# A change to a kernel

A Trainium2 kernel in raw Bass. Each change is traced through the code before it is run; then its result is given, and at the end why.

## The inputs

From the reference program:

~~~python
D_MODEL = 1024
BATCH = 1
SEQ = 1024
DEPTH = 1
GRID_W = 64
CTX_LEN = 256
MLA_HEADS = 8
QK_NOPE = 64
QK_ROPE = 32
V_HEAD = 64
Q_LORA = 384
KV_LORA = 256
Q_BLOCK = 128
ROPE_THETA = 10000.0
MLA_SCALE = (QK_NOPE + QK_ROPE) ** -0.5
M_HEADS = 4
M_DQK = 64
M_DV = 128
CHUNK = 128
N_EXPERTS = 32
TOP_K = 4
D_FF = 1024
SWIGLU_LIMIT = 7.0
SWIGLU_ALPHA = 1.702
MOE_BLOCK = 128
EPS = 1e-6
MLA_WIDTH = MLA_HEADS * V_HEAD
MLSTM_WIDTH = M_HEADS * M_DV
MIX_WIDTH = MLA_WIDTH + MLSTM_WIDTH
IN_SPLITS = (Q_LORA, KV_LORA, QK_ROPE, M_HEADS * M_DQK, M_HEADS * M_DQK, MLSTM_WIDTH, MLSTM_WIDTH, 4 * M_HEADS)
IN_WIDTH = sum(IN_SPLITS)
kernel_name = "hybrid_mla_mlstm_moe_dit_block"
_drawn_inputs = setup_inputs
def setup_inputs(seed: int = 0) -> dict:
    key = jax.random.key(seed)
    ks = jax.random.split(key, 24)
    L, D = DEPTH, D_MODEL
    nrm = lambda k, shape, scale: jax.random.normal(k, shape, jnp.float32) * scale
    gain = lambda k, shape: 1.0 + nrm(k, shape, 0.05)
    b_gates = (nrm(ks[9], (L, 4, M_HEADS), 0.3) + jnp.array([0.0, 3.0, 0.0, 3.0], jnp.float32)[None, :, None]).reshape(L, 4 * M_HEADS)
    return {
        "x": nrm(ks[0], (BATCH, SEQ, D), 1.0),
        "c": nrm(ks[1], (BATCH, D), 1.0),
        "ctx": nrm(ks[2], (BATCH, CTX_LEN, D), 1.0),
        "c_ctx": nrm(ks[3], (D,), 1.0),
        "w_mod": nrm(ks[4], (L, D, 6 * D), D ** -0.5),
        "b_mod": nrm(ks[5], (L, 6 * D), 0.01),
        "norm1_g": gain(ks[6], (L, D)),
        "w_in": nrm(ks[7], (L, D, IN_WIDTH), D ** -0.5),
        "b_gates": b_gates,
        "q_norm_g": gain(ks[8], (L, Q_LORA)),
        "w_uq": nrm(ks[10], (L, Q_LORA, MLA_HEADS * (QK_NOPE + QK_ROPE)), Q_LORA ** -0.5),
        "kv_norm_g": gain(ks[11], (L, KV_LORA)),
        "w_ukv": nrm(ks[12], (L, KV_LORA, MLA_HEADS * (QK_NOPE + V_HEAD)), KV_LORA ** -0.5),
        "m_norm_g": gain(ks[13], (L, MLSTM_WIDTH)),
        "w_out": nrm(ks[14], (L, MIX_WIDTH, D), MIX_WIDTH ** -0.5),
        "norm2_g": gain(ks[15], (L, D)),
        "router_w": nrm(ks[16], (L, D, N_EXPERTS), D ** -0.5),
        "router_b": nrm(ks[17], (L, N_EXPERTS), 0.01),
        "w_gu": nrm(ks[18], (L, N_EXPERTS, D, 2 * D_FF), D ** -0.5),
        "b_gu": nrm(ks[19], (L, N_EXPERTS, 2 * D_FF), 0.01),
        "w_down": nrm(ks[20], (L, N_EXPERTS, D_FF, D), D_FF ** -0.5),
        "b_down": nrm(ks[21], (L, N_EXPERTS, D), 0.01),
        "final_norm_g": gain(ks[22], (D,)),
    }
def setup_inputs(seed=0):
    import zlib
    import numpy as np
    out = dict(_drawn_inputs(seed))
    spreads = {}
    factors = {'q_norm_g': 6.347, 'router_b': 3.201, 'b_gu': 8.0, 'b_down': 8.0}
    for name, (base, spread) in spreads.items():
        noise = np.random.default_rng([zlib.crc32(name.encode()), seed]).standard_normal(out[name].shape)
        drawn = base * np.exp(spread * noise) if base else spread * noise
        out[name] = __import__('jax').numpy.asarray(drawn.astype(out[name].dtype))
    for name, factor in factors.items():
        out[name] = (out[name] * factor).astype(out[name].dtype)
    return out
~~~

## The kernel

This version passes the check below. Parts that the changes do not touch are left out, as marked.

~~~python
from collections import namedtuple
from contextlib import contextmanager
import numpy as np
import concourse.bass as bass
from concourse import mybir
F32 = mybir.dt.float32
F32R = mybir.dt.float32r
BF16 = mybir.dt.bfloat16
I32 = mybir.dt.int32
U32 = mybir.dt.uint32
ALU = mybir.AluOpType
ACT = mybir.ActivationFunctionType
AX = mybir.AxisListType
P = 128
D = 1024
KD = D // P
SEQ = 1024
CTX = 256
TX = SEQ // P
TC = CTX // P
NT = TC + TX
KEYS = SEQ + CTX
EPS = 1e-6
QL, KVL, NOPE, ROPE, VH, HEADS = 384, 256, 64, 32, 64, 8
MH, MQK, MV = 4, 64, 128
# ... lines 26 to 35 left out
R_N1, R_QN, R_KVN, R_MN = 32, 40, 43, 45
# ... lines 37 to 42 left out
    def sem(name):
        taken.append(nc.alloc_semaphore(f"{phase}_{name}"))
        return taken[-1]
# ... lines 46 to 48 left out
    def __init__(self, eng, sem, start=0):
        self.eng, self.sem, self.start, self.n = eng, sem, start, 0
    def done(self, ins):
        ins.then_inc(self.sem, 1)
        self.n += 1
        self.eng.wait_ge(self.sem, self.start + self.n)
# ... lines 55 to 60 left out
    def at(self, name, shape, dt, offset):
        return self.nc.alloc_sbuf_tensor_at(name, shape, dt, offset=offset)
# ... lines 63 to 69 left out
def phase_modulation(nc, a, m, PS):
    WIDE = 2 * D
    with semaphores(nc, "modulation") as sem:
# ... lines 73 to 95 left out
        with nc.Block() as block:
# ... lines 97 to 118 left out
            def _(dve):
# ... lines 120 to 137 left out
                dve.tensor_tensor(m.w_kv_lo[:, 0, :], m.wKV[:, 0, :], m.w_kv_hi[:, 0, :].bitcast(F32), ALU.subtract).then_inc(m.s_wl0, 1)
# ... lines 139 to 171 left out
            def _(act):
# ... lines 173 to 179 left out
                act.dma_start(m.bgates[:, :], a["b_gates"].to_broadcast([P, 16])).then_inc(s_ld, 16)
# ... lines 181 to 183 left out
                act.activation(cexp[:, :], PS[:, 2, 0:16], ACT.Exp, scale=-1.0).then_inc(s_exp, 1)
# ... lines 185 to 187 left out
                act.activation(st[:, 3:4], st[:, 0:1], ACT.Ln, bias=m.eps[:, 0:1], scale=1.0 / D).then_inc(s_st, 1)
                act.wait_ge(s_st, 2)
                act.activation(st[:, 4:5], st[:, 3:4], ACT.Exp, scale=-0.5).then_inc(s_st, 1)
# ... lines 191 to 193 left out
def phase_projection(nc, a, m, PS):
    ROWS = 64
    QK_, KVK = QL // P, KVL // P
    NA = 2 * MH * MQK
    with semaphores(nc, "projection") as sem:
# ... lines 199 to 204 left out
        s_mu, s_mk, s_mr = sem("later_mod_done"), sem("later_mod_kept"), sem("later_mod_ready")
        s_ms = [sem("later_mod_stored0"), sem("later_mod_stored1")]
        s_wB, s_wO = sem("latent_weights_in"), sem("ogate_weights_in")
        s_wh, s_wl, s_xh, s_xl = sem("mixer_weights_hi"), sem("mixer_weights_lo"), sem("hx_hi_ready"), sem("hx_lo_ready")
        s_oh, s_ol, s_sh, s_sl = sem("ogate_weights_hi"), sem("ogate_weights_lo"), sem("sweep_hx_hi_ready"), sem("sweep_hx_lo_ready")
# ... lines 210 to 219 stand in the diff
        m.s_bc = [sem(f"gate_rows_spread{b}") for b in range(4)]
        o_lat = SB0 + 4608 + 4 * (TX * MH * MV + NT * MH * (MV + 1) + NT * MH * MQK + 2 * SEQ)
        (wm,), end = m.run(o_lat, [("later_wmod", [P, KD, 512], F32)])
        assert end <= m.W
        (xn, bm), end = m.run(SB0 + 4608, [("xn", [P, D], F32), ("later_bmod", [P, TX, P], F32)])
        assert end <= SB0 + 4608 + 4 * TX * MH * MV
        wOh = m.at("w_ogate_hi", [P, KD, 512], F32R, m.wA_at)
        wOl = m.at("w_ogate_lo", [P, KD, 512], F32R, m.W)
        wKVh, wKVl = m.w_kv_hi, m.w_kv_lo
        wVGl = m.at("w_vg_lo", [P, KD, 272], F32R, m.wA_at + 16384)
        wVGh = [m.at("w_vg_hi0", [P, KD // 2, 272], F32R, m.W + 32768), m.at("w_vg_hi1", [P, KD // 2, 272], F32R, o_lat + 16384)]
        assert m.W + 32768 + 4352 <= m.wA_at and o_lat + 16384 + 4352 <= m.W
        xh = [m.at(f"hx_hi{j}", [P, KD, P], F32R, SB0 + 4608 + 8192 + 4096 * j) for j in range(2)]
        xl = m.at("hx_lo", [P, KD, P], F32R, m.R1 + 32768)
        sxh = [m.at(f"sweep_hi{j}", [P, KD, P], F32R, m.wA_at + (25088 if j else 16384)) for j in range(2)]
        sxl = [m.at(f"sweep_lo{j}", [P, KD, P], F32R, m.wA_at + (25088 if j else 16384) + 4096) for j in range(2)]
        QB = (0, 2)
        hx = [m.at(f"hx{t}", [P, KD, P], F32, m.R1 + 4096 * t if t < 8 else m.R1 + 32768 + 4 * KEYS + 4096 * (t - 8)) for t in range(NT)]
        after_hx = m.R1 + 32768 + 4 * KEYS + 8192
# ... lines 239 to 250 left out
        (gg, gab, gln, ra, rwi, rem, rm, mprev, rdec, m.dcol), late_at = m.run(m.wA_at, [
            ("gates", [P, NT, P], F32), ("gab", [P, NT, 8], F32), ("gln", [P, NT, 8], F32),
            ("ra", [ROWS, KEYS], F32), ("rwi", [ROWS, KEYS], F32), ("rem", [ROWS, KEYS], F32),
            ("rm", [ROWS, KEYS], F32), ("mprev", [ROWS, NT + 1], F32), ("rdec", [ROWS, NT], F32), ("dcol", [P, 4, NT], F32)])
        (rws, m.qcol), end = m.run(late_at, [("rws", [ROWS, KEYS], F32), ("qcol", [P, 4, NT, 8], F32)])
# ... lines 256 to 262 left out
        hx_at = [m.R1 + 4096 * t if t < 8 else m.R1 + 32768 + 4 * KEYS + 4096 * (t - 8) for t in range(NT)]
# ... lines 264 to 266 left out
        cq_at = m.W - 4 * (NT * 4 * MH + (KVL // P) * KEYS + (QL // P) * SEQ)
        hx3 = [m.at(f"hx_hi_of3_{e}", [P, KD // 2, P], F32R, cq_at + 4 * (SEQ * e + SEQ // 2)) for e in range(2)]
        def latent_hi(k, lo, hi):
            if k < 6:
                return wLh[:, k, lo:hi]
            if lo == C_Q:
                return q67[:, k - 6, :]
# ... lines 274 to 280 stand in the diff
        for b in range(4):
            (x, y), end = m.run(end, [(f"rowm{b}", [P, MH, P], F32), (f"roww{b}", [P, 2, P], F32)])
            m.rowm.append(x)
            m.roww.append(y)
        assert end <= m.R1 + 5 * 4096
# ... lines 286 to 290 left out
        T = PS[:, 6:8, :].rearrange("p b n -> p (b n)")
        xsrc = a["x"].rearrange("b (t p) d -> (b t) p d", p=P)
        DIRS = ((0, 1), (32, -1))
        ORDER = (list(range(NT)), list(range(TC - 1, -1, -1)) + list(range(NT - 1, TC - 1, -1)))
        G0 = 3
        UB = (4, 5)
        CTX = [(2 * i + d + 1, ORDER[d][i], d) for i in range(TC) for d in range(2)]
        QWS = 3
        def spread(sp, x):
            i, d = TC + (x - 1) // 2, (x - 1) % 2
            t, b = ORDER[d][i], x % 4
            sp.dma_start(m.rowm[b].rearrange("p h n -> p (h n)"), a["rowm"][t:t + 1, d, :].to_broadcast([P, MH * P])).then_inc(m.s_bc[b], 16)
            for e in range(2):
                sp.dma_start(m.roww[b][64 * e:64 * e + 64, :, :].rearrange("p c n -> p (c n)"),
                             a["roww"][t:t + 1, d, e, :].to_broadcast([64, 2 * P])).then_inc(m.s_bc[b], 16)
        m.spread, m.ORDER = spread, ORDER
        with nc.Block() as block:
            @block.gpsimd
            def _(pool):
# ... lines 310 to 316 stand in the diff
                pool.memset(selp[:, :, :], 0.0).then_inc(s_pc, 1)
                pool.wait_ge(s_pc, 1)
                v = selp[:, :, :].rearrange("r (d c) (e n) -> r d (c e) n", d=2, e=2)
                for d in range(2):
# ... lines 321 to 326 stand in the diff
                ins.then_inc(s_cst, 1)
                pool.wait_ge(s_qcd, 2)
                for n, t, d in CTX:
                    if n > 2:
                        pool.wait_ge(s_u, n - 2)
                    w = m.qcol[:, QWS, t, 4 * d:4 * d + 4].rearrange("p (h o) -> p h o", o=1)
                    pool.tensor_tensor(m.kw[d][:, :, :], m.mk[:, t, :].rearrange("p (h n) -> p h n", h=MH),
                                       w.to_broadcast([P, MH, MQK]), ALU.mult).then_inc(s_kw, 1)
            @block.sync
            def _(sp):
# ... lines 337 to 347 left out
                sp.dma_start(xt[TC % 2][:, :], xsrc[0]).then_inc(m.s_x[TC % 2], 16)
# ... lines 349 to 368 left out
                for d in range(2):
                    dst = a["rowm"][:, d, :].rearrange("t (h n) -> h t n", n=P)
                    sp.dma_start(dst, rm[32 * d:32 * d + MH, :].rearrange("h (t n) -> h t n", n=P)).then_inc(s_rows, 16)
                    for e in range(2):
                        dst = a["roww"][:, d, e, :].rearrange("t (c n) -> c t n", n=P)
                        sp.dma_start(dst, rwi[32 * d + e:32 * d + MH:2, :].rearrange("c (t n) -> c t n", n=P)).then_inc(s_rows, 16)
# ... lines 375 to 379 left out
            def _(act):
                chain = Chain(act, s_ca)
                def rstd(ssq, out, n, signal, stats=st):
                    chain.done(act.activation(stats[:, 3:4], ssq, ACT.Ln, bias=m.eps[:, 0:1], scale=1.0 / n))
                    act.activation(out, stats[:, 3:4], ACT.Exp, scale=-0.5).then_inc(signal, 1)
# ... lines 385 to 390 left out
                def hx_copy(t):
                    act.wait_ge(s_xT, t + 1) if t else act.wait_ge(m.s_xT0, 1)
                    sc, sh = (m.s1c, R_CSH1) if t < TC else (m.s1x, R_SH1)
                    for k in range(KD // 2):
                        ins = act.activation(hx[t][:, k, :], T[:, k * P:(k + 1) * P], ACT.Identity,
                                             scale=sc[:, k:k + 1], bias=m.cols[:, sh + k:sh + k + 1])
# ... lines 397 to 403 left out
                def sweep_hi(u):
# ... lines 405 to 410 left out
                    act.activation(sxh[u % 2][:, :, :], hx[u + TC][:, :, :], ACT.Copy).then_inc(s_sh, 1)
# ... lines 412 to 424 left out
                for t in range(NT):
# ... lines 426 to 441 left out
                    if x:
                        act.wait_ge(s_mu, t - TC + 1)
                        act.activation(m.mqT[:, :, (t - TC) * P:(t - TC + 1) * P], PS[:, 5, 0:2 * P].rearrange("p (c n) -> p c n", c=2),
                                       ACT.Copy, scale=MQK ** -0.5).then_inc(s_emq, 1)
                        if t - TC:
                            act.wait_ge(s_mr, t - TC)
                        act.activation(mraw[:, :], PS[:, 5, 2 * P:3 * P], ACT.Copy).then_inc(s_mk, 1)
                for u in range(TX):
# ... lines 450 to 454 left out
                    act.activation(m.og[:, u, :], PS[:, u % 2, :], ACT.Copy).then_inc(s_eo, 1)
# ... lines 456 to 473 left out
                for t in range(NT):
                    x = t >= TC
                    if x:
                        act.wait_ge(s_q, t - TC + 1)
# ... lines 478 to 487 left out
                    if t == 1:
                        act.wait_ge(s_fa, 1)
                        chain.done(act.activation(gln[:, :, :], gab[:, :, :], ACT.Exp, scale=-1.0))
                        act.activation(gln[:, :, :], gln[:, :, :], ACT.Ln, bias=1.0).then_inc(s_fl, 1)
                    if t == 6:
# ... lines 493 to 503 stand in the diff
                dve.memset(m.vaug[:, :, :, MV:MV + 1], 1.0)
                def x_norm(t):
                    dve.wait_ge(s_rstd, t + 1)
                    if t > 1:
                        dve.wait_ge(s_xT, t)
                    dve.tensor_scalar(xn[:, :], xt[t % 2][:, :], st[:, 4:5], None, ALU.mult).then_inc(s_xn, 1)
                def hx_copy(t):
                    dve.wait_ge(s_xT, t + 1) if t else dve.wait_ge(m.s_xT0, 1)
                    sc, sh = (m.s1c, R_CSH1) if t < TC else (m.s1x, R_SH1)
                    for k in range(KD // 2, KD):
                        ins = dve.tensor_scalar(hx[t][:, k, :], T[:, k * P:(k + 1) * P], sc[:, k:k + 1],
                                                m.cols[:, sh + k:sh + k + 1], ALU.mult, ALU.add)
                    ins.then_inc(s_hxd, 1)
                def hx_lo(t):
# ... lines 518 to 520 left out
                    dve.tensor_tensor(xl[:, :, :], hx[t][:, :, :], xh[t % 2][:, :, :].bitcast(F32), ALU.subtract).then_inc(s_xl, 1)
                def sweep_lo(u):
                    dve.wait_ge(s_sh, u + 1)
                    dve.tensor_tensor(sxl[u % 2][:, :, :], hx[u + TC][:, :, :], sxh[u % 2][:, :, :].bitcast(F32), ALU.subtract).then_inc(s_sl, 1)
                dve.sem_inc(s_xn, 1)
                hx_copy(0)
                for k in range(1, KD):
# ... lines 528 to 531 left out
                    dve.tensor_tensor(wKVl[:, k, :], m.wKV[:, k, :], wKVh[:, k, :].bitcast(F32), ALU.subtract).then_inc(s_wl, 1)
# ... lines 533 to 535 left out
                for e in range(2):
                    dve.wait_ge(s_wh, KD + e - 1)
                    dve.tensor_tensor(wVGl[:, 4 * e:4 * e + 4, 256:272], m.wVG[:, 4 * e:4 * e + 4, 256:272],
                                      wVGh[e][:, :, 256:272].bitcast(F32), ALU.subtract).then_inc(s_wl, 1)
                for k in range(KD):
                    dve.wait_ge(s_wh, KD + k + 1)
                    dve.tensor_tensor(wVGl[:, k, 0:256], m.wVG[:, k, 0:256], wVGh[k // 4][:, k % 4, 0:256].bitcast(F32), ALU.subtract).then_inc(s_wl, 1)
                for t in range(NT):
# ... lines 544 to 553 left out
                    else:
                        for c in range(4):
                            dve.wait_ge(s_oh, c + 1)
                            dve.tensor_tensor(wOl[:, 2 * c:2 * c + 2, :], m.wO[:, 2 * c:2 * c + 2, :], wOh[:, 2 * c:2 * c + 2, :].bitcast(F32),
                                              ALU.subtract).then_inc(s_ol, 1)
# ... lines 559 to 566 left out
                for u in range(1, TX):
                    sweep_lo(u)
                gd = Chain(dve, s_gd)
                dve.wait_ge(m.s_ld, 16 * 3)
                fb = gg[:, :, :].rearrange("p t (q d r) -> p t q d r", q=2, d=2)[:, :, :, :, 0:MH]
# ... lines 572 to 586 stand in the diff
                    bias = m.bgates[:, :].rearrange("p (a n) -> p a n", a=1).to_broadcast([P, NT, 16])
                    gd.done(dve.tensor_tensor(m.g16[:, :, :], m.g16[:, :, :], bias, ALU.add))
                    for d in range(2):
                        dve.tensor_copy(fb[:, :, 0, d, :], g4[:, :, d, 0, :])
                        gd.done(dve.tensor_scalar(fb[:, :, 1, d, :], g4[:, :, d, 1, :], 0.0, None, ALU.min))
                        gd.done(dve.scalar_tensor_tensor(out=f4[:, :, d, :], in0=g4[:, :, d, 1, :], scalar=-1.0, in1=g4[:, :, d, 1, :],
                                                         op0=ALU.mult, op1=ALU.max))
                    dve.sem_inc(s_fa, 1)
                def log_gates():
                    dve.wait_ge(s_fl, 1)
                    for d in range(2):
                        ins = dve.tensor_tensor(fb[:, :, 1, d, :], fb[:, :, 1, d, :], l4[:, :, d, :], ALU.subtract)
                    ins.then_inc(s_pad, 1)
                def gate_rows():
                    dve.wait_ge(s_gT, 1)
# ... lines 602 to 629 stand in the diff
                    ins.then_inc(s_ex, 1)
                    for half, e in ((0, P - 1), (32, 0)):
                        ml = c3(rm)[half:half + 32, :, e:e + 1]
                        ins = dve.tensor_tensor(rdec[half:half + 32, :], mprev[half:half + 32, 0:NT], ml.rearrange("p t o -> p (t o)"), ALU.subtract)
                    ins.then_inc(s_ex, 1)
# ... lines 635 to 643 left out
                def latent_weights_low(lo, hi):
                    for k in range(0, KD, 2):
                        if lo == C_Q:
# ... lines 647 to 665 left out
                def context_update(n, t, d):
                    if n == 1:
                        dve.wait_ge(s_cst, 4)
# ... lines 669 to 674 left out
                for t in range(NT):
                    x = t >= TC
                    if t:
                        dve.wait_ge(s_cT, t)
                    else:
                        dve.wait_ge(s_xT, NT)
                    if x:
                        dve.wait_ge(s_qr, t - TC + 1)
# ... lines 683 to 685 left out
                    kr = PS[:, 1, KVL:KVL + ROPE]
                    gd.done(dve.tensor_tensor(krn[:, :], kr, m.cs_tab[:, t, :], ALU.mult))
                    swapped = kr.rearrange("p (s n) -> p s n", s=2)[:, ::-1, :]
                    gd.done(dve.tensor_tensor(krt[:, :].rearrange("p (s n) -> p s n", s=2), swapped,
# ... lines 690 to 693 left out
                    if t + 2 < NT:
                        latent_x_low(t + 2)
                    if t == 0:
                        gate_parts()
                    elif t == 1:
# ... lines 699 to 724 stand in the diff
                        columns(1)
                    elif t == 9:
                        context_update(*CTX[2])
                        context_update(*CTX[3])
            @block.tensor
            def _(pe):
                def x_transposes(t):
                    pe.wait_ge(s_xn, t + 1)
                    for k in range(KD):
                        tr = pe.transpose(T[:, k * P:(k + 1) * P], xn[:, k * P:(k + 1) * P], m.ident[:, :])
                    tr.then_inc(s_xT, 1)
                def group(t, w, bank, lo, hi, signal):
                    for k in range(KD):
                        mm = pe.matmul(PS[:, bank, 0:hi - lo], hx[t][:, k, :], w[:, k, lo:hi], start=(k == 0), stop=(k == KD - 1))
# ... lines 739 to 785 left out
                for u in range(TX):
                    pe.wait_ge(s_sh, u + 1)
                    if u > 1:
                        pe.wait_ge(s_eo, u - 1)
# ... lines 790 to 805 left out
                def gate_transposes():
# ... lines 807 to 811 left out
                    tr.then_inc(s_gT, 1)
                def column_transposes(pair, tiles):
# ... lines 814 to 821 left out
                    if pair:
                        pe.wait_ge(s_cst, 3)
# ... lines 824 to 837 left out
                pe.wait_ge(s_eo, TX)
                pe.wait_ge(s_ekv, NT)
                latent_group(0, 1, C_KV, C_MQ, s_lat, 0)
                for t in range(NT):
                    u = t - TC
                    if TC <= t + 1 < NT:
                        latent_group(t + 1, QB[(t + 1) % 2], C_Q, C_KV, s_q, 1)
                    if t == 2:
                        gate_transposes()
                    elif t == 7:
                        column_transposes(0, (ra, rwi))
                    elif t == 9:
                        context_products(*CTX[0])
# ... lines 851 to 859 stand in the diff
                    for k in range(KVK):
                        pe.transpose(T[:, (4 + k) * P:(5 + k) * P], ckvn[:, k * P:(k + 1) * P], m.ident[:, :])
                    if u >= 0:
                        pe.transpose(T[:, QL:QL + P], m.mk[:, t, 0:P], m.ident[:, :])
                        pe.transpose(T[:, 7 * P:8 * P], m.mk[:, t, P:2 * P], m.ident[:, :])
                    pe.transpose(T[0:ROPE, 6 * P:7 * P], krn[:, :], m.ident[:, :]).then_inc(s_cT, 1)
                    if t + 1 < NT:
                        latent_group(t + 1, 1, C_KV, C_MQ, s_lat, 2)
                    if t == 7:
                        column_transposes(1, (rem, rws))
                    elif t == 9:
                        context_products(*CTX[2])
                        context_products(*CTX[3])
def phase_mlstm(nc, a, m, PS):
    STEPS = [(x, TC + (x - 1) // 2, (x - 1) % 2) for x in range(1, 2 * TX + 1)]
    QA, QWI, QEM, QWS = range(4)
    UB = (4, 7)
    with semaphores(nc, "mlstm") as sem:
# ... lines 878 to 908 left out
        with nc.Block() as block:
# ... lines 910 to 920 left out
            def _(pool):
                for x, i, d in STEPS:
                    t, b, step = m.ORDER[d][i], x % 4, 1 - 2 * d
                    pool.wait_ge(m.s_bc[b], 48 * ((x - 1) // 4 + 1))
                    pool.affine_select(out=m.rowm[b][:, :, :], in_=m.rowm[b][:, :, :], compare_op=ALU.is_ge, fill=1e30,
                                       base=0, pattern=[[0, MH], [step, P]], channel_multiplier=-step).then_inc(s_msk, 1)
                    if x > 2:
                        pool.wait_ge(s_num, x - 2)
                    pool.tensor_tensor(qw[d][:, :, :], m.mqT[:, :, (t - TC) * P:(t - TC + 1) * P], m.roww[b][:, :, :], ALU.mult).then_inc(s_qw, 1)
# ... lines 930 to 932 left out
                    pool.tensor_tensor(kw[d][:, :, :], m.mk[:, t, :].rearrange("p (h n) -> p h n", h=MH),
                                       w.to_broadcast([P, MH, MQK]), ALU.mult).then_inc(s_kw, 1)
# ... lines 935 to 1018 left out
def phase_attention(nc, a, m, PS):
# ... lines 1020 to 1026 left out
    with semaphores(nc, "attention") as sem:
# ... lines 1028 to 1037 left out
        s_st, s_ex, s_pv, s_rc, s_o = sem("key_scores_done"), sem("exps_ready"), sem("pv_done"), sem("sums_inverted"), sem("attention_written")
# ... lines 1039 to 1086 left out
        with nc.Block() as block:
            @block.sync
            def _(sp):
                def load(h, j):
                    sp.dma_start(wqh[j][:, :, 0:DQ], uq[:, :, h, :]).then_inc(s_w[j], 16)
                    sp.dma_start(wkh[j][:, :, :], ukv[:, :, h, 0:NOPE]).then_inc(s_w[j], 16)
# ... lines 1093 to 1102 left out
                for dst, row in ((g1bc, M_G1), (s2bc, M_SC2), (sh2bc, M_SH2)):
                    sp.dma_start(dst[:, :], a["mod"][0:1, row:row + D].to_broadcast([P, D])).then_inc(s_oe, 16)
                sp.dma_start(n2bc[:, :], a["norm2_g"].to_broadcast([P, D])).then_inc(s_oe, 16)
                sp.dma_start(rbbc[:, :], a["router_b"].to_broadcast([P, NE])).then_inc(s_oe, 16)
# ... lines 1107 to 1113 left out
            def _(pool):
                def add(h, half, op):
                    done = 18 * h + (9 * half + op)
                    pool.wait_ge(s_ex, h * NST + (NT * half + op + 2))
# ... lines 1118 to 1139 left out
            def _(act):
                act.preload_act_table_set("natural_log_exp_and_others")
                def k_hi(h, j):
                    act.wait_ge(s_kp, h + 1)
                    act.activation(kTh[j][0:NOPE, 0:KH], flat[0:NOPE, 0:KH], ACT.Copy)
                    act.activation(kTh[j][0:NOPE, KH:], flat[NOPE:P, 0:KH], ACT.Copy).then_inc(s_kh, 1)
# ... lines 1146 to 1150 left out
                def mixer_rstd(h):
# ... lines 1152 to 1155 left out
                    act.activation(msln[:, :], msv[:, 2, :], ACT.Ln, bias=m.eps[:, 0:1], scale=1.0 / MV).then_inc(s_gl, 1)
                    act.wait_ge(s_gl, h + 1)
                    act.activation(msv[:, 1, :], msln[:, :], ACT.Exp, scale=-0.5).then_inc(s_gr, 1)
                def sums_inverse(h, half):
# ... lines 1160 to 1162 left out
                    act.activation(inv[0:VH, :], inv[0:VH, :], ACT.Exp, scale=-1.0).then_inc(s_rc, 1)
                def exps(h, lo, hi):
                    for n in range(lo, hi):
# ... lines 1166 to 1168 left out
                        act.activation(probT[:, n % NT, :], PS[:, T0 + n % 3, :], ACT.Exp).then_inc(s_ex, 1)
# ... lines 1170 to 1203 left out
            def _(dve):
                def swap(h, j):
                    dve.wait_ge(s_w[j], 16 * (h - j) + 32)
                    dve.tensor_copy(wqh[j][:, :, DQ:DQ + 16], wqh[j][:, :, DQ - 16:DQ])
                    dve.tensor_copy(wqh[j][:, :, DQ + 16:P], wqh[j][:, :, NOPE:NOPE + 16]).then_inc(s_rot, 1)
                def k_lo(h, j):
                    dve.wait_ge(s_kh, h + 1)
                    dve.tensor_tensor(kTl[j][0:NOPE, 0:KH], flat[0:NOPE, 0:KH], kTh[j][0:NOPE, 0:KH].bitcast(F32), ALU.subtract)
                    dve.tensor_tensor(kTl[j][0:NOPE, KH:], flat[NOPE:P, 0:KH], kTh[j][0:NOPE, KH:].bitcast(F32), ALU.subtract).then_inc(s_kl, 1)
                def q_rope(h):
                    for c in range(2):
# ... lines 1215 to 1218 left out
                        dve.tensor_tensor(rtmp[NOPE:DQ, :], PS[96:128, S0 + c, :], cst[96:128, cols], ALU.mult).then_inc(s_qc, 1)
# ... lines 1220 to 1224 left out
                def q_lo(h, j):
                    dve.wait_ge(s_qh, h + 1)
                    dve.tensor_tensor(qTl[j][0:DQ, :], qraw[:, :], qTh[j][0:DQ, :].bitcast(F32), ALU.subtract).then_inc(s_ql, 1)
                def maxima(h, lo, hi):
                    for u in range(lo, hi):
                        dve.wait_ge(s_s, h * NQ + (u + 1))
                        dve.tensor_reduce(negmax[:, u:u + 1], flat[:, 0:KEYS], AX.X, ALU.max, negate=True).then_inc(s_mx, 1)
                def max_rows(h, j, half):
                    dve.wait_ge(s_nt, 2 * h + (half + 1))
                    rows = qTh[j][DQ:AUG, half * HALF:(half + 1) * HALF].rearrange("r (c n) -> r c n", c=HQ)
                    dve.tensor_tensor(rows, PS[0:HQ, R0, 0:P].unsqueeze(1).to_broadcast([HQ, HQ, P]),
                                      m.ident[0:HQ, 0:HQ].unsqueeze(2).to_broadcast([HQ, HQ, P]), ALU.mult).then_inc(s_nr, 1)
# ... lines 1237 to 1299 left out
                def w_lo(k):
                    dve.wait_ge(s_wh, k + 1)
                    dve.tensor_tensor(m.w_lo[:, k, :], m.w_out[:, k, :], m.w_hi[k][:, :].bitcast(F32), ALU.subtract).then_inc(s_wl, 1)
# ... lines 1303 to 1308 left out
            def _(pe):
# ... lines 1310 to 1349 left out
                def key_scores(h, j, n):
# ... lines 1351 to 1358 left out
                    if n >= 3:
                        pe.wait_ge(s_ex, h * NST + (n - 2))
# ... lines 1361 to 1363 left out
                def weigh(h, j, half, i):
# ... lines 1365 to 1367 left out
                    pe.wait_ge(s_ex, h * NST + (NT * half + 2 * i + 2))
# ... lines 1369 to 1420 left out
def phase_output(nc, a, m, PS):
    with semaphores(nc, "output") as sem:
# ... lines 1423 to 1465 left out
        with nc.Block() as block:
            @block.sync
            def _(sp):
# ... lines 1469 to 1475 left out
                for t in range(TX):
# ... lines 1477 to 1485 left out
                    if t == 3:
                        sp.wait_ge(s_bp, 28)
                        sp.dma_start(bdn, a["b_down"].rearrange("l e n -> (l e) n")).then_inc(s_di, 16)
                        sp.dma_start(g2rows, a["mod"][0:1, M_G2:M_G2 + D].to_broadcast([NE, D])).then_inc(s_di, 16)
# ... lines 1490 to 1518 left out
            def _(act):
# ... lines 1520 to 1529 left out
                def square(t, j):
# ... lines 1531 to 1535 left out
                    act.activation(xst[:, 2:3], xst[:, 3:4], ACT.Exp, scale=-0.5).then_inc(s_xr, 1)
# ... lines 1537 to 1551 left out
            def _(dve):
# ... lines 1553 to 1603 left out
                for k in range(m.W_EARLY, KD):
                    dve.wait_ge(s_wh, k - m.W_EARLY + 1)
                    dve.tensor_tensor(wlo[:, k, :], m.w_out[:, k, :], whi[k][:, :].bitcast(F32), ALU.subtract).then_inc(s_wl, 1)
# ... lines 1607 to 1689 left out
NW = 12
# ... lines 1691 to 1726 left out
def phase_route(nc, a, m, PS):
    TK = TX * TOPK
    with semaphores(nc, "route") as sem:
# ... lines 1730 to 1776 left out
        with nc.Block() as block:
# ... lines 1778 to 1785 left out
            def _(pool):
                gs = gt.rearrange("p t k -> p (t k)")
                pool.wait_ge(s_gs, 1)
                pool.tensor_tensor(ohg[:, :, :], oh[:, :, :], gs.unsqueeze(2).to_broadcast([P, TK, NE]), ALU.mult).then_inc(s_ohg, 1)
# ... lines 1790 to 1792 left out
                pool.tensor_tensor(first_of[:, :], tok1, tok1[:, 0:1].to_broadcast([P, TX]), ALU.subtract).then_inc(s_fn, 1)
                pool.tensor_tensor(first_no[:, :, 0], mask[:, :, 0], lane.to_broadcast([P, TX]), ALU.mult).then_inc(s_fn, 1)
# ... lines 1795 to 1807 left out
                for c in range(TX // CH):
                    n, js = TOPK * CH, slice(TOPK * CH * c, TOPK * CH * (c + 1))
                    pool.wait_ge(s_cs, c + 1)
                    pool.tensor_tensor(pairs[:, js, 1, :], colsel[:, js, :], gs[:, js].unsqueeze(2).to_broadcast([P, n, NBLK]), ALU.mult).then_inc(s_pair, 1)
            @block.scalar
            def _(act):
# ... lines 1814 to 1820 left out
                for c in range(2):
                    act.wait_ge(s_sq, c + 1)
                    act.activation(first_sel[:, c, :, :], first_sq[:, c, :, :], ACT.Relu, scale=-1.0, bias=ones[:, 0:1]).then_inc(s_fs, 1)
                act.wait_ge(s_gt, 1)
                act.activation(m.gT[m.E, :, :].rearrange("p t n -> p (t n)"), PS[m.E, 4:6, :].rearrange("p b n -> p (b n)"), ACT.Copy)
                for t in range(TX):
                    js = slice(TOPK * t, TOPK * t + TOPK)
                    act.wait_ge(s_cs, t // CH + 1)
                    act.activation(pairs[:, js, 0, :], colsel[:, js, :], ACT.Copy, scale=tok1[:, t:t + 1]).then_inc(s_tp, 1)
# ... lines 1830 to 1860 left out
            def _(dve):
# ... lines 1862 to 1867 left out
                dve.tensor_tensor(gt[:, :, :], mx[:, :, 0:TOPK], bc(mx[:, :, 0:1], [P, TX, TOPK]), ALU.subtract).then_inc(s_top, 1)
# ... lines 1869 to 1951 left out
N_SPLIT = 2 * N192 + NBIG
# ... lines 1953 to 1955 left out
def phase_experts(nc, a, m, PS):
# ... lines 1957 to 1960 left out
    with semaphores(nc, "experts") as sem:
# ... lines 1962 to 2038 left out
        with nc.Block() as block:
            @block.sync
            def _(sp):
                sp.dma_start(g2bc[:, :], a["mod"][0:1, M_G2:M_G2 + D].to_broadcast([P, D])).then_inc(s_gb, 16)
# ... lines 2043 to 2076 left out
                lo = (n1 + N_SPLIT) * NW
                sp.wait_ge(s_lo, lo + 5)
# ... lines 2079 to 2084 left out
                sp.wait_ge(s_lo, lo + 9)
# ... lines 2086 to 2089 left out
                sp.wait_ge(s_lo, lo + 10)
                sp.dma_start(fgain[:, :], a["final_norm_g"].unsqueeze(0).to_broadcast([P, D])).then_inc(s_fg, 16)
# ... lines 2092 to 2408 left out
            def _(act):
# ... lines 2410 to 2423 left out
                def hidden_kept(half, parts, which):
                    act.wait_ge(s_tp, which)
                    for part in sorted(parts, key=lambda part: not part.tiles):
                        p, bank, ks = part.n, part.upper if half else part.lower, slice(4 * half, 4 * half + 4)
                        if part.tiles:
                            act.activation(hTr[p][:, ks, 0:P // part.tiles], folded(bank, part.tiles), ACT.Copy, scale=1.0 / ALPHA).then_inc(s_eh, 1)
                        else:
                            act.activation(hTh[p][:, ks, :], turned(bank), ACT.Copy, scale=1.0 / ALPHA).then_inc(s_eh, 1)
# ... lines 2432 to 2483 left out
                def moving(v, how, before):
# ... lines 2485 to 2491 left out
                    def hidden_parts(j):
                        act.wait_ge(s_h, 2 * v + (j + 1))
                        for p in range(2):
                            k = 4 * j + 2 * p
                            act.activation(hTm[:, k:k + 2, 0, 0:n], hidm[:, p, :, 0:n], ACT.Copy, scale=1.0 / ALPHA).then_inc(s_eh, 1)
# ... lines 2497 to 2549 left out
                def rstd(t):
                    col = slice(t, t + 1)
                    act.wait_ge(s_ss, t + 1)
                    act.activation(lg[:, col], ss[:, col], ACT.Ln, bias=epsf[:, 0:1], scale=1.0 / D).then_inc(s_ln, 1)
                    act.activation(var[:, col], ss[:, col], ACT.Identity, bias=epsf[:, 0:1], scale=1.0 / D).then_inc(s_v, 1)
                    act.wait_ge(s_ln, t + 1)
                    act.activation(rs[:, col], lg[:, col], ACT.Exp, scale=-0.5).then_inc(s_r, 1)
# ... lines 2557 to 2561 left out
            def _(dve):
                n1 = last_block(dve)
                def turn_kept(dst, half, parts, banks, which, scale=1.0):
                    hi, lo = dst
# ... lines 2566 to 2580 left out
                def split(c, done):
                    dve.wait_ge(s_hi, done)
                    dve.tensor_tensor(wl[c % SLOTS][:, :], w[c][:, :], wh[c % SLOTS][:, :].bitcast(F32), ALU.subtract).then_inc(s_lo, 1)
                xT, hT = (xTh, xTl), (hTh, hTl)
                dve.tensor_copy(sel[:, :], m.esel[:, 0:1].to_broadcast([96, 2 * P])).then_inc(s_sel, 1)
# ... lines 2586 to 2632 left out
                def selector(v):
                    dve.wait_ge(s_bias, v + 1)
                    dve.tensor_copy(sel[:, :], m.esel[:, bass.ds(v + 1, 1)].to_broadcast([96, 2 * P])).then_inc(s_sel, 1)
# ... lines 2636 to 2796 left out
                dve.tensor_tensor(bparts[NE:2 * NE, :], braw[NE:2 * NE, :], bparts[NE:2 * NE, :].bitcast(F32), ALU.subtract).then_inc(s_bk, 1)
                dve.wait_ge(s_gk, 1)
                dve.tensor_tensor(gparts[2 * NE:, :, :], graw[2 * NE:, :, :], gparts[2 * NE:, :, :].bitcast(F32), ALU.subtract).then_inc(s_gk, 1)
# ... lines 2800 to 2809 left out
                for g in range(2):
                    cols = slice(512 * g, 512 * g + 512)
                    dve.wait_ge(s_yh, g + 1)
                    dve.tensor_tensor(yl[:, cols], y0[:, cols], yh[:, cols].bitcast(F32), ALU.subtract).then_inc(s_yl, 1)
# ... lines 2814 to 2818 left out
                def scale(t):
# ... lines 2820 to 2831 left out
def build_program(nc, a, last=9):
# ... lines 2833 to 2840 left out
    (m.ident, m.cols, m.s1x, m.s1c, m.csilu, m.eps, m.bgates, m.cs_tab, m.sn_tab), end = m.run(SB0, [
        ("ident", [P, P], F32), ("cols", [P, N_COLS], F32), ("s1x", [P, KD], F32), ("s1c", [P, KD], F32),
        ("csilu", [P, KD, 32], F32), ("eps", [P, 1], F32), ("bgates", [P, 16], F32),
        ("cs_tab", [P, NT, ROPE], F32), ("sn_tab", [P, NT, ROPE], F32)])
    m.tabs_at = end - 2 * 4 * NT * ROPE
    assert end <= SB0 + 4608
    (m.og, m.vaug, m.mk, m.mqT, m.cqT, m.ckvT, m.g16), end = m.run(SB0 + 4608, [
        ("og", [P, TX, MH * MV], F32), ("vaug", [P, NT, MH, MV + 1], F32), ("mk", [P, NT, MH * MQK], F32),
        ("mqT", [P, 2, SEQ], F32), ("cqT", [P, QL // P, SEQ], F32), ("ckvT", [P, KVL // P, KEYS], F32),
        ("g16", [P, NT, 4 * MH], F32)])
    m.W = end
    (m.wO, m.wL), m.wA_at = m.run(end, [("w_ogate", [P, KD, MH * MV], F32), ("w_latents", [P, KD, C_MQ], F32)])
    (m.wKV, m.wVG, m.wMQ), m.R1 = m.run(m.wA_at, [
        ("w_kv", [P, KD, 512], F32), ("w_vg", [P, KD, 272], F32), ("w_mq", [P, KD, MH * MQK], F32)])
    m.kT0 = m.at("kT0", [NOPE + ROPE, KEYS], F32, m.R1 + 32768)
    with nc.psum_tensor("PS", [P, 8, 512], F32) as PS:
# ... lines 2857 to 2904 left out
~~~

## The check

Each version is built for the chip and then run in the instruction-level simulator with its race detector on. The run must end, and the outputs must be finite and agree with the reference within bounds. A version can fail by a data race, a semaphore race, a deadlock, NaN or inf, wrong values, a read of memory that it has not written, or a refusal by the build. The simulator fills memory that was never written with NaN and refuses most reads of bytes that still belong to an earlier tile.

## Change 1, to the kernel above

~~~diff
--- before.py
+++ after.py
@@ -210,10 +210,11 @@
         s_q, s_lat, s_o = sem("cq_done"), sem("ckv_done"), sem("o_gate_done")
         s_qr, s_kr = sem("cq_rstd_ready"), sem("ckv_rstd_ready")
         s_ctn, s_cT = sem("latents_normed"), sem("latentsT_in_psum")
-        s_cTa, s_cTd, s_eo = sem("cqT_kept"), sem("ckvT_kept"), sem("o_gate_kept")
+        s_cTa, s_eo = sem("latentsT_kept"), sem("o_gate_kept")
         s_cst, s_pc, s_gd = sem("mlstm_constants"), sem("mlstm_constant_chain"), sem("gate_chain")
         s_fa, s_fl, s_pad, s_gT = sem("abs_f_ready"), sem("log1p_ready"), sem("gates_padded"), sem("gatesT_in_psum")
         s_ex, s_exd = sem("exponents_ready"), sem("exponentials_ready")
+        s_keep = sem("chunk_resets_set")
         s_qc, s_qcd = sem("columns_in_psum"), sem("columns_kept")
         s_lwh, s_lwl, s_lxh, s_lxl = sem("latent_weights_hi"), sem("latent_weights_lo"), sem("latent_hx_hi_ready"), sem("latent_hx_lo_ready")
         s_rows, s_kw, s_u, s_c = sem("gate_rows_stored"), sem("context_k_weighted"), sem("context_products_done"), sem("context_state_updated")
@@ -274,7 +275,8 @@
             return kv7[:, :] if k == 7 else kv6[:, :]
         def latent_x_hi(t, k):
             return hx3[k // 4][:, k % 4, :] if t == 3 else hxh[t][:, k, :]
-        ri, rf, rb = ra, rwi, rem
+        ri, rf, rb = ra, rwi, rm
+        resets = m.at("chunk_resets", [ROWS, KEYS], F32, m.wA_at)
         (m.mkT,), end = m.run(m.R1, [("mkT", [P, 2, SEQ], F32)])
         assert end <= m.R1 + 2 * 4096
         m.rowm, m.roww = [], []
@@ -310,7 +312,7 @@
                 pool.memset(bm[:, :, :], 0.0).then_inc(s_bz, 1)
                 pool.wait_ge(s_o, TX)
                 pool.memset(gg[:, :, :], 0.0).then_inc(s_cst, 1)
-                pool.memset(rb[:, :], 0.0)
+                pool.memset(rem[:, :], 0.0)
                 pool.memset(mprev[:, :], 0.0)
                 pool.memset(rm[:, :], 0.0).then_inc(s_cst, 1)
                 pool.wait_ge(s_xT, NT)
@@ -321,6 +323,10 @@
                     ins = pool.affine_select(out=v[:, d], in_=v[:, d], compare_op=ALU.not_equal, fill=1.0, base=-32 * d,
                                              pattern=[[-1, 4], [0, MQK]], channel_multiplier=1)
                 ins.then_inc(s_cst, 1)
+                pool.wait_ge(s_gT, 1)
+                pool.memset(resets[:, :], 1.0).then_inc(s_keep, 1)
+                pool.wait_ge(s_keep, 1)
+                pool.memset(resets.rearrange("r (t n) -> r t n", n=P)[:, :, 0:1], 0.0).then_inc(s_keep, 1)
                 pool.wait_ge(s_lat, 9)
                 for d in range(2):
                     ins = pool.memset(m.cst[d][:, :, :], 0.0)
@@ -493,11 +499,18 @@
                         for n, (r, scale) in enumerate(((rwi, -1.0), (rem, -1.0), (rws, 1.0), (rdec, 1.0))):
                             act.wait_ge(s_ex, n + 1)
                             act.activation(r[:, :], r[:, :], ACT.Exp, scale=scale).then_inc(s_exd, 1)
-                    if x:
-                        act.wait_ge(s_cT, t + 1)
+                    act.wait_ge(s_cT, t + 1)
+                    for k in range(KVK):
+                        act.activation(m.ckvT[:, k, t * P:(t + 1) * P], T[:, (4 + k) * P:(5 + k) * P], ACT.Copy,
+                                             scale=m.cols[:, R_KVN + k:R_KVN + k + 1])
+                    ins = act.activation(m.kT0[NOPE:NOPE + ROPE, t * P:(t + 1) * P], T[0:ROPE, 6 * P:7 * P], ACT.Copy)
+                    if not x:
+                        ins.then_inc(s_cTa, 1)
+                    else:
                         for k in range(QK_):
                             ins = act.activation(m.cqT[:, k, (t - TC) * P:(t - TC + 1) * P], T[:, k * P:(k + 1) * P], ACT.Copy,
                                                  scale=m.cols[:, R_QN + k:R_QN + k + 1])
+                        act.activation(m.mkT[:, 1, (t - TC) * P:(t - TC + 1) * P], T[:, 7 * P:8 * P], ACT.Copy)
                         act.activation(m.mkT[:, 0, (t - TC) * P:(t - TC + 1) * P], T[:, QL:QL + P], ACT.Copy).then_inc(s_cTa, 1)
             @block.vector
             def _(dve):
@@ -572,15 +585,11 @@
                 g4 = m.g16[:, :, :].rearrange("p t (d q h) -> p t d q h", d=2, q=2)
                 f4 = gab[:, :, :].rearrange("p t (d h) -> p t d h", d=2)
                 l4 = gln[:, :, :].rearrange("p t (d h) -> p t d h", d=2)
-                def chunk(r, d, t):
-                    p0, step = DIRS[d]
-                    return r[p0:p0 + MH, t * P:(t + 1) * P][:, ::step]
-                def last(r, d, t):
-                    p0, step = DIRS[d]
-                    e = t * P + (P - 1 if step == 1 else 0)
-                    return r[p0:p0 + MH, e:e + 1]
                 def c3(r):
                     return r[:, :].rearrange("p (t n) -> p t n", n=P)
+                def sequence(r, d, lo, hi):
+                    p0, step = DIRS[d]
+                    return r[p0:p0 + MH, lo:hi][:, ::step]
                 def gate_parts():
                     dve.wait_ge(s_evg, NT)
                     dve.wait_ge(s_cst, 1)
@@ -602,28 +611,32 @@
                     rows = PS[:, G0:G0 + 3, :].rearrange("p b n -> p (b n)")
                     dve.tensor_copy(ri[:, :], rows[0:ROWS, 0:KEYS])
                     gd.done(dve.tensor_copy(rf[:, :], rows[ROWS:P, 0:KEYS]))
-                def sums(lo, hi):
-                    dve.wait_ge(s_cst, 2)
-                    for t in range(lo, hi):
-                        for d in range(2):
-                            ins = dve.tensor_tensor_scan(chunk(rb, d, t), chunk(rf, d, t), chunk(rf, d, t), 0.0, ALU.add, ALU.bypass)
-                    gd.done(ins)
-                def maxima(lo, hi):
-                    for i in range(lo, hi):
-                        for d in range(2):
-                            t, p0 = ORDER[d][i], DIRS[d][0]
-                            ins = dve.tensor_tensor_scan(chunk(rm, d, t), chunk(ra, d, t), chunk(ra, d, t),
-                                                         mprev[p0:p0 + MH, t:t + 1], ALU.max, ALU.max)
-                        gd.done(ins)
-                        for d in range(2):
-                            t, p0 = ORDER[d][i], DIRS[d][0]
-                            nxt = ORDER[d][i + 1] if i + 1 < NT else NT
-                            ins = dve.tensor_tensor(mprev[p0:p0 + MH, nxt:nxt + 1], last(rb, d, t), last(rm, d, t), ALU.add)
-                        gd.done(ins)
-                def exponents():
+                def sums(d):
+                    if d == 0:
+                        dve.wait_ge(s_cst, 2)
+                        dve.wait_ge(s_keep, 2)
+                    p0 = DIRS[d][0]
+                    gd.done(dve.tensor_tensor_scan(sequence(rb, d, 0, KEYS), resets[p0:p0 + MH, :], sequence(rf, d, 0, KEYS), 0.0, ALU.mult, ALU.add))
+                def maxima(d):
+                    if d == 0:
+                        gd.done(dve.tensor_tensor_scan(sequence(rem, d, 0, KEYS), sequence(rf, d, 0, KEYS), sequence(ri, d, 0, KEYS), 0.0, ALU.add, ALU.max))
+                        return
+                    gd.done(dve.tensor_tensor_scan(sequence(rem, d, 0, TC * P), sequence(rf, d, 0, TC * P), sequence(ri, d, 0, TC * P), 0.0, ALU.add, ALU.max))
+                    p0 = DIRS[d][0]
+                    gd.done(dve.tensor_tensor_scan(sequence(rem, d, TC * P, KEYS), sequence(rf, d, TC * P, KEYS), sequence(ri, d, TC * P, KEYS),
+                                                   rem[p0:p0 + MH, 0:1], ALU.add, ALU.max))
+                def carried_maxima():
+                    ends, p0, p1 = c3(rem), DIRS[0][0], DIRS[1][0]
+                    dve.tensor_copy(mprev[p0:p0 + MH, 1:NT], ends[p0:p0 + MH, 0:NT - 1, P - 1])
+                    dve.tensor_copy(mprev[p1:p1 + MH, TC:NT - 1], ends[p1:p1 + MH, TC + 1:NT, 0])
+                    dve.tensor_copy(mprev[p1:p1 + MH, 0:TC - 1], ends[p1:p1 + MH, 1:TC, 0])
+                    gd.done(dve.tensor_copy(mprev[p1:p1 + MH, NT - 1:NT], ends[p1:p1 + MH, 0, 0:1]))
+                def first_exponents():
+                    gd.done(dve.tensor_tensor(rm[:, :], rem[:, :], rb[:, :], ALU.subtract))
+                    carried_maxima()
                     mp = mprev[:, 0:NT].rearrange("p (t o) -> p t o", o=1)
-                    dve.tensor_tensor(c3(rwi), c3(rm), mp.to_broadcast([ROWS, NT, P]), ALU.subtract).then_inc(s_ex, 1)
-                    dve.tensor_tensor(rem[:, :], rm[:, :], rb[:, :], ALU.add).then_inc(s_ex, 1)
+                    dve.tensor_tensor(c3(rwi), c3(rm), mp.to_broadcast([ROWS, NT, P]), ALU.subtract).then_inc(s_ex, 2)
+                def last_exponents():
                     for half, e in ((0, P - 1), (32, 0)):
                         ml = c3(rm)[half:half + 32, :, e:e + 1]
                         ins = dve.tensor_tensor(c3(rws)[half:half + 32], c3(ra)[half:half + 32], ml.to_broadcast([32, NT, P]), ALU.subtract)
@@ -699,26 +712,20 @@
                         log_gates()
                     elif t == 2:
                         gate_rows()
-                        sums(0, NT // 2)
+                        sums(0)
                     elif t == 3:
-                        sums(NT // 2, NT)
+                        sums(1)
+                        maxima(0)
+                    elif t == 4:
+                        maxima(1)
                         gd.done(dve.tensor_tensor(ra[:, :], ri[:, :], rb[:, :], ALU.subtract))
-                    elif t == 4:
-                        maxima(0, NT // 2)
                     elif t == 5:
-                        maxima(NT // 2, NT)
+                        first_exponents()
                     elif t == 6:
-                        exponents()
+                        last_exponents()
                     elif t == 9:
                         context_update(*CTX[0])
                         context_update(*CTX[1])
-                    dve.wait_ge(s_cT, t + 1)
-                    if x:
-                        dve.tensor_copy(m.mkT[:, 1, (t - TC) * P:(t - TC + 1) * P], T[:, 7 * P:8 * P])
-                    for k in range(KVK):
-                        dve.tensor_scalar(m.ckvT[:, k, t * P:(t + 1) * P], T[:, (4 + k) * P:(5 + k) * P],
-                                          m.cols[:, R_KVN + k:R_KVN + k + 1], None, ALU.mult)
-                    dve.tensor_copy(m.kT0[NOPE:NOPE + ROPE, t * P:(t + 1) * P], T[0:ROPE, 6 * P:7 * P]).then_inc(s_cTd, 1)
                     if t == 7:
                         columns(0)
                     elif t == 8:
@@ -851,9 +858,7 @@
                         context_products(*CTX[1])
                     pe.wait_ge(s_ctn, t + 1)
                     if t:
-                        pe.wait_ge(s_cTd, t)
-                    if u >= 1:
-                        pe.wait_ge(s_cTa, u)
+                        pe.wait_ge(s_cTa, t)
                     if u >= 0:
                         for k in range(QK_):
                             pe.transpose(T[:, k * P:(k + 1) * P], cqn[:, k * P:(k + 1) * P], m.ident[:, :])
~~~

### Trace

1. The hunks in order.
 - Semaphores: `s_cTd` goes, `s_cTa` now means all latents kept, and `s_keep` is new.
 - `rb` moves from `rem` to `rm`; `resets` [64, 1280] F32 is placed at `m.wA_at`.
 - Pool: the `memset` of `rb` now names `rem`; two memsets of `resets` follow `s_gT`.
 - ACT: takes over `ckvT`, `kT0` rows 64..95 and `mkT[:, 1]`, for every tile.
 - DVE: `chunk` and `last` go. `sums` and `maxima` use long scans and, with `carried_maxima`, `first_exponents` and `last_exponents`, are scheduled over t = 2..6, and the copies out of `T` go with their `s_cT` wait.
 - PE: waits `s_cTa >= t` before tile t's transposes.

2. `resets` against its bytes. `gates` is the first entry of the run at `m.wA_at`: 10*128*4 = 5120 bytes per partition. `resets` takes 1280*4 = 5120 on partitions 0..63, exactly over `gg`. Could a gate value still be needed? `fb` writes into `gg` end with `log_gates` (`s_pad`), and PE transposes it in `gate_transposes`, whose last transpose raises `s_gT`. Pool waits `s_gT >= 1` before the first memset. `gate_rows` reads PSUM, not `gg`. The overlay is ordered.

3. The two memsets overlap. The first raises `s_keep` to 1, Pool waits 1, and the second raises it to 2. DVE's `sums(0)` waits `s_cst` 2 and `s_keep` 2. Pool is the only incrementer. The Trainium skill's GPSIMD page warns that consecutive Pool instructions do not synchronise the cores; the wait covers that here. `sums(1)` follows on the same queue.

4. Can Pool's new wait on `s_gT` deadlock? `s_cst` 3 is raised before it. `s_gT` needs PE at t = 2, which needs `s_pad` from DVE t = 1, which needs `s_fl` from ACT t = 1, which needs `s_fa` from DVE t = 0; `gate_parts` there needs `s_cst` 1, already given. The later `s_cst` 4 is wanted by `context_update` at t = 9. No cycle.

5. The sums scan. The old call `(rf, rf, 0.0, ADD, BYPASS)` fits the form: state = (in0 op0 state) op1 in1. The new one is resets*state + f. For d = 0, zeros at 0, 128, ... restart each chunk. For d = 1 the data run 1279 down to 0 while `resets` runs forward; step 128 is element 1151, the start of tile 8 reversed, so boundaries still agree. Both inputs start at partition 0 or both at 32: no quadrant mismatch.

6. The maxima scan gives m = max(f + m_before, i), starting at 0. For d = 0, tiles 0..9 run in order. For d = 1, `ORDER` is 1, 0, 9, ..., 2: the first scan covers 255..0, and the second 1279..256 starts from `rem[32:36, 0:1]`, the end of tile 0. `gd.done` separates them, and column 0 lies outside the second output.

7. `carried_maxima`. For d = 0, `mprev[1..9]` takes ends of tiles 0..8. For d = 1: `mprev[2..8]` takes column 0 of tiles 3..9, `mprev[0]` that of tile 1, `mprev[9]` that of tile 0; `mprev[1]` stays 0. This matches `ORDER`. Column 10, formerly written, is outside `0:NT`, which `rdec` and `mp` use.

8. Is a buffer overwritten early? `ri` is `ra`, `rf` is `rwi`, `rb` is `rm`. `maxima(1)` is the last reader of `rf` and the last scan reading `ri`; then `ra = ri - rb` runs at t = 4 with `rm` still holding sums. At t = 5 `rm = rem - rb` is in place, then `rwi` is written. The old rm was max(a) with rem = rm + rb; now rem = m and rm = m - b, equal apart from fp32 rounding. `ra` and `rm` share the same b, so exponents stay consistent.

9. Pad rows 4..31 and 36..63: `rem`, `mprev` and `rm` are zeroed by Pool before `s_cst` 2, and `ri`, `rf` are copied on all 64 rows. Full-row subtractions and Exps read written, finite data.

10. `s_ex`: `rwi` now increments by 2, `rws` makes 3, `rdec` 4. ACT waits 1, 2, 3, 4 as before. `rem` was completed through `gd` waits before the step to 2, and its later DVE readers (`rm` subtraction, copies) also precede it, so ACT's in-place Exp of `rem` is ordered. The Trainium skill's summary says compute semaphores increment by 1; whether the builder refuses 2 is not shown, and this remains a small doubt.

11. `s_cTa` counts: tiles 0 and 1 raise it on the `kT0` copy, tiles 2..9 on `mkT[:, 0]`, the last ACT instruction of the tile. After tile t it is t+1. PE at t = 1 waits 1, at t = 5 waits 5, at t = 9 waits 9. ACT is strict FIFO per the skill, so the last increment stands behind the earlier reads of banks 6 and 7.

12. ACT now also waits at t = 0 and 1: a cycle? At t = 0, `s_cT` 1 needs DVE's `s_ctn`, fed by ACT's rstd earlier in the iteration. At t = 1, PE first runs `latent_group(2)`; DVE makes low parts of t+2 at t, before its branches, so tile 2 comes from t = 0. ACT's matching high part must precede the loop end, but lines 478-487 are left out. At t = 6 ACT waits `s_ex` 4; DVE t = 6 needs `s_cT` 6, hence `s_cTa` 5, from ACT t = 4. ACT then waits `s_cT` 7, needing `s_cTa` 6, given at t = 5. No cycle appears.

13. The removed DVE wait on `s_cT >= t+1`: does the next iteration still protect `ckvn` and `krn`? Its head has `dve.wait_ge(s_cT, t)`, the same value for the new t. `columns` and `context_update` have their own signals; parts of them are left out.

14. New ACT writes over old bytes. `kT0` lies on `xl` at `m.R1 + 32768`; `mkT[:, 1]` lies on `hx1`. PE read `xl` earlier on its queue, DVE's writes and reads precede `s_ctn`, and ACT starts after `s_cT`, which follows both. `kT0` takes T partitions 0..31 to 64..95; ACT moves across partitions likewise in `k_hi`. AP scales of `ACT.Copy` match the existing `cqT` lines.

15. Weighing: no certain fault follows. The riskiest access is `resets` over `gg`, closed by `pool.wait_ge(s_gT, 1)`; next is PE reusing `T`, closed by `pe.wait_ge(s_cTa, t)`. The leftover doubts are the increment of 2 and the unprinted lines. The forecast is a pass.

Verdict before the run: it passes the check (chance of passing: 82 in 100).

### Result

The version passed the check. It also gave the right result on a Trainium2 chip.

## Why change 1 passed

A near version failed with a data race:

~~~text
PsumBankConflict: PSUM bank conflict (core 0): DVE READ(PS) and the earlier Activation READ(PS) both use PSUM bank 7, partitions 0-31, and nothing orders them: the earlier instruction is Activation instruction #176 and engine DVE is only synchronized with Activation instructions through #174.
Prior Instruction I-779 : ACT Activation out=[dt.float32@ckvT_63_set+1280:[[2560, 128], [1, 128]]] in=[dt.float32@PS_set+3712:[[4096, 128], [1, 128]], 0, dt.float32@cols_50_set+44:[[49, 128], [1, 1]], 0] func=ActivationFunctionType.Copy  update:S[projection_cqT_kept]++1
[cut]
~~~

From that version to this one:

~~~diff
--- before.py
+++ after.py
@@ -211,5 +211,5 @@
         s_qr, s_kr = sem("cq_rstd_ready"), sem("ckv_rstd_ready")
         s_ctn, s_cT = sem("latents_normed"), sem("latentsT_in_psum")
-        s_cTa, s_cTd, s_eo = sem("cqT_kept"), sem("ckvT_kept"), sem("o_gate_kept")
+        s_cTa, s_eo = sem("latentsT_kept"), sem("o_gate_kept")
         s_cst, s_pc, s_gd = sem("mlstm_constants"), sem("mlstm_constant_chain"), sem("gate_chain")
         s_fa, s_fl, s_pad, s_gT = sem("abs_f_ready"), sem("log1p_ready"), sem("gates_padded"), sem("gatesT_in_psum")
@@ -502,6 +502,7 @@
                     act.wait_ge(s_cT, t + 1)
                     for k in range(KVK):
-                        ins = act.activation(m.ckvT[:, k, t * P:(t + 1) * P], T[:, (4 + k) * P:(5 + k) * P], ACT.Copy,
+                        act.activation(m.ckvT[:, k, t * P:(t + 1) * P], T[:, (4 + k) * P:(5 + k) * P], ACT.Copy,
                                              scale=m.cols[:, R_KVN + k:R_KVN + k + 1])
+                    ins = act.activation(m.kT0[NOPE:NOPE + ROPE, t * P:(t + 1) * P], T[0:ROPE, 6 * P:7 * P], ACT.Copy)
                     if not x:
                         ins.then_inc(s_cTa, 1)
@@ -726,6 +727,4 @@
                         context_update(*CTX[0])
                         context_update(*CTX[1])
-                    dve.wait_ge(s_cT, t + 1)
-                    dve.tensor_copy(m.kT0[NOPE:NOPE + ROPE, t * P:(t + 1) * P], T[0:ROPE, 6 * P:7 * P]).then_inc(s_cTd, 1)
                     if t == 7:
                         columns(0)
@@ -859,6 +858,4 @@
                         context_products(*CTX[1])
                     pe.wait_ge(s_ctn, t + 1)
-                    if t:
-                        pe.wait_ge(s_cTd, t)
                     if t:
                         pe.wait_ge(s_cTa, t)
~~~

The easiest place to break is bank 7, which holds the second half of `T`. In tile 0, `ckvT` reads columns 512 to 767 of `T`, and `kT0` reads columns 768 to 895 on partitions 0-31. All lie in bank 7.

In the near version ACT read the first and DVE the second, each after only `s_cT`. ACT's I-779 reads at element 3712 = 7*512 + 128, the k = 1 slice of tile 0. Nothing made DVE wait for it. The DVE instruction is not printed. Likely it is the removed `dve.tensor_copy(m.kT0[...` just after `dve.wait_ge(s_cT, t + 1)`, whose partitions 0-31 match.

The rule comes from the message and the PSUM skill page: two engines may not access one bank × quadrant together, read against read included.

Here `ins = act.activation(m.kT0[NOPE:NOPE + ROPE, ...` puts that read on ACT, and `mkT[:, 1]` goes there too. The printed lines leave no DVE copy out of `T` in the tile loop. `pe.wait_ge(s_cTa, t)` then holds PE back from overwriting `T`; the last ACT read of each tile raises it.

The overlay of `resets` on `gg` is closed by `pool.wait_ge(s_gT, 1)`, and `s_keep` orders the two memsets with the scan.

The trace in hindsight. The forecast was right. Step 11, with the s_cTa count, and step 2, with the overlay, decided it. Only step 1 is loose: `mkT[:, 1]` is copied for tiles 2 to 9 alone, not for every tile.

The central risk got no step: ACT and DVE both reading bank 7. Step 13 treated the removed DVE wait only through `ckvn`, `krn`, `columns` and `context_update`, and step 15 ranked `resets` over `gg` first. Step 11's FIFO sentence covers the reads before the last increment; the skill pages give strict FIFO for that queue.

The result settles step 10's doubt about `then_inc(s_ex, 2)`: it built and ran, on the chip too. Steps 12 and 13 rested partly on left-out lines, ACT's high parts and `columns` or `context_update`; the run showed no deadlock or race there.

To carry over. When copies out of a shared PSUM tile move between engines, list every reader by bank and 32-partition quadrant, and check that no two engines read one such region after the same wait alone.
